# Moving the adaLN shift from a VectorE row add into a TensorE bias matmul on the transposed LayerNorm output, with its constants, DRAM rows and buffer renewals

A Trainium2 kernel in Tile, reviewed for correctness before it was run.

## The reference

~~~python
import math
import jax, jax.numpy as jnp
from jax import lax
import numpy as np
D_MODEL = 1024
BATCH = 1
SEQ = 512
DEPTH = 2
N_MIXERS = 2
N_Q_HEADS = 8
N_KV_HEADS = 2
HEAD_DIM = D_MODEL // N_Q_HEADS
Q_PER_KV = N_Q_HEADS // N_KV_HEADS
ROT_DIM = HEAD_DIM // 4
ROPE_THETA = 500000.0
WINDOW = 128
BLOCK = 128
D_RNN = 3 * D_MODEL // 2
N_RNN_BLOCKS = 16
RNN_BLOCK_W = D_RNN // N_RNN_BLOCKS
CONV_W = 4
CONV_LEFT = 2
LRU_C = 8.0
D_FF = 4 * D_MODEL
DN_ALPHA = (2.0 * DEPTH) ** 0.25
DN_BETA = (8.0 * DEPTH) ** -0.25
LN_EPS = 1e-5
ADA_INIT = 0.5
N_ATTN_LAYERS = (DEPTH + N_MIXERS - 1) // N_MIXERS
N_RNN_LAYERS = DEPTH // N_MIXERS
kernel_name = "hybrid_swa_rglru_adaln_deepnorm_encoder"
def layer_norm(x, g, b):
    xf = x.astype(jnp.float32)
    mu = jnp.mean(xf, axis=-1, keepdims=True)
    var = jnp.mean(jnp.square(xf - mu), axis=-1, keepdims=True)
    y = (xf - mu) * lax.rsqrt(var + LN_EPS)
    return (y * g.astype(jnp.float32) + b.astype(jnp.float32)).astype(x.dtype)
def ada_modulation(c, w, b):
    mod = jax.nn.silu(c) @ w + b
    shift, scale, gate = jnp.split(mod, 3, axis=-1)
    return shift[:, None, :], scale[:, None, :], gate[:, None, :]
def partial_rope(t, cos, sin):
    half = ROT_DIM // 2
    tr = t[..., :ROT_DIM].astype(jnp.float32)
    t1, t2 = tr[..., :half], tr[..., half:]
    cs, sn = cos[None, :, None, :], sin[None, :, None, :]
    rot = jnp.concatenate([t1 * cs - t2 * sn, t2 * cs + t1 * sn], axis=-1).astype(t.dtype)
    return jnp.concatenate([rot, t[..., ROT_DIM:]], axis=-1)
def windowed_gqa(h, w_in, w_out, sinks):
    B, S, _ = h.shape
    nblk = S // BLOCK
    qkv = h @ w_in
    q, k, v = jnp.split(qkv, [N_Q_HEADS * HEAD_DIM, (N_Q_HEADS + N_KV_HEADS) * HEAD_DIM], axis=-1)
    q = q.reshape(B, S, N_Q_HEADS, HEAD_DIM)
    k = k.reshape(B, S, N_KV_HEADS, HEAD_DIM)
    v = v.reshape(B, S, N_KV_HEADS, HEAD_DIM)
    pos = jnp.arange(S, dtype=jnp.float32)
    inv_freq = ROPE_THETA ** (-jnp.arange(0, ROT_DIM, 2, dtype=jnp.float32) / ROT_DIM)
    ang = pos[:, None] * inv_freq[None, :]
    cos, sin = jnp.cos(ang), jnp.sin(ang)
    q = partial_rope(q, cos, sin)
    k = partial_rope(k, cos, sin)
    qb = q.reshape(B, nblk, BLOCK, N_KV_HEADS, Q_PER_KV, HEAD_DIM)
    def band(t):
        tp = jnp.pad(t, ((0, 0), (BLOCK, BLOCK), (0, 0), (0, 0)))
        tb = tp.reshape(B, nblk + 2, BLOCK, N_KV_HEADS, HEAD_DIM)
        return jnp.concatenate([tb[:, :-2], tb[:, 1:-1], tb[:, 2:]], axis=2)
    kb, vb = band(k), band(v)
    scores = jnp.einsum("bnqhgd,bnjhd->bnhgqj", qb, kb,
                        preferred_element_type=jnp.float32) * (HEAD_DIM ** -0.5)
    blk = jnp.arange(nblk)[:, None, None] * BLOCK
    qpos = blk + jnp.arange(BLOCK)[None, :, None]
    kpos = blk - BLOCK + jnp.arange(3 * BLOCK)[None, None, :]
    valid = (jnp.abs(qpos - kpos) <= WINDOW) & (kpos >= 0) & (kpos < S)
    scores = jnp.where(valid[None, :, None, None], scores, -jnp.inf)
    sink = sinks.astype(jnp.float32).reshape(N_KV_HEADS, Q_PER_KV)[None, None, :, :, None, None]
    m = jnp.maximum(jnp.max(scores, axis=-1, keepdims=True), sink)
    p = jnp.exp(scores - m)
    denom = jnp.sum(p, axis=-1, keepdims=True) + jnp.exp(sink - m)
    probs = (p / denom).astype(v.dtype)
    o = jnp.einsum("bnhgqj,bnjhd->bnqhgd", probs, vb)
    o = o.reshape(B, S, N_Q_HEADS * HEAD_DIM)
    return o @ w_out
def centred_depthwise_conv(x, w, b):
    S = x.shape[1]
    xp = jnp.pad(x, ((0, 0), (CONV_LEFT, CONV_W - 1 - CONV_LEFT), (0, 0)))
    out = xp[:, 0:S] * w[0] + b
    for j in range(1, CONV_W):
        out = out + xp[:, j:j + S] * w[j]
    return out
def rg_lru(x, w_a, b_a, w_x, b_x, lam, reverse):
    B, S, _ = x.shape
    xb = x.reshape(B, S, N_RNN_BLOCKS, RNN_BLOCK_W)
    r = jax.nn.sigmoid((jnp.einsum("bsni,nij->bsnj", xb, w_a).reshape(B, S, D_RNN) + b_a).astype(jnp.float32))
    i = jax.nn.sigmoid((jnp.einsum("bsni,nij->bsnj", xb, w_x).reshape(B, S, D_RNN) + b_x).astype(jnp.float32))
    log_a = -LRU_C * r * jax.nn.softplus(-lam.astype(jnp.float32))
    a = jnp.exp(log_a)
    mult = jnp.sqrt(-jnp.expm1(2.0 * log_a))
    u = mult * (i * x.astype(jnp.float32))
    def combine(left, right):
        a_l, b_l = left
        a_r, b_r = right
        return a_l * a_r, a_r * b_l + b_r
    _, hs = lax.associative_scan(combine, (a, u), axis=1, reverse=reverse)
    return hs
def recurrent_block(h, w_in, conv_w, conv_b, w_a, b_a, w_x, b_x, lam, w_out):
    z = h @ w_in
    xr, gate = jnp.split(z, 2, axis=-1)
    xr = centred_depthwise_conv(xr, conv_w, conv_b)
    y = (rg_lru(xr, w_a[0], b_a[0], w_x[0], b_x[0], lam[0], reverse=False)
         + rg_lru(xr, w_a[1], b_a[1], w_x[1], b_x[1], lam[1], reverse=True))
    y = y.astype(h.dtype) * jax.nn.gelu(gate)
    return y @ w_out
def sq_relu_mlp(h, w1, w2):
    return jnp.square(jax.nn.relu(h @ w1)) @ w2
def setup_inputs(seed: int = 0) -> dict:
    key = jax.random.key(seed)
    ks = jax.random.split(key, 24)
    nrm = lambda k, shape, s: jax.random.normal(k, shape, jnp.float32) * s
    u = jax.random.uniform(ks[17], (N_RNN_LAYERS, 2, D_RNN), jnp.float32, 0.9, 0.999)
    s_lam = u ** (1.0 / LRU_C)
    lam = jnp.log(s_lam) - jnp.log1p(-s_lam)
    return {
        "x": nrm(ks[0], (BATCH, SEQ, D_MODEL), 1.0),
        "c": nrm(ks[1], (BATCH, D_MODEL), 1.0),
        "ada_w": nrm(ks[2], (DEPTH, 2, D_MODEL, 3 * D_MODEL), ADA_INIT * D_MODEL ** -0.5),
        "ada_b": nrm(ks[3], (DEPTH, 2, 3 * D_MODEL), 0.01),
        "ln_g": 1.0 + nrm(ks[4], (DEPTH, 2, D_MODEL), 0.02),
        "ln_b": nrm(ks[5], (DEPTH, 2, D_MODEL), 0.02),
        "attn_w_in": nrm(ks[6], (N_ATTN_LAYERS, D_MODEL, (N_Q_HEADS + 2 * N_KV_HEADS) * HEAD_DIM), D_MODEL ** -0.5),
        "attn_w_out": nrm(ks[7], (N_ATTN_LAYERS, N_Q_HEADS * HEAD_DIM, D_MODEL), DN_BETA * (N_Q_HEADS * HEAD_DIM) ** -0.5),
        "attn_sinks": nrm(ks[8], (N_ATTN_LAYERS, N_Q_HEADS), 1.0),
        "rnn_w_in": nrm(ks[9], (N_RNN_LAYERS, D_MODEL, 2 * D_RNN), D_MODEL ** -0.5),
        "rnn_conv_w": nrm(ks[10], (N_RNN_LAYERS, CONV_W, D_RNN), CONV_W ** -0.5),
        "rnn_conv_b": nrm(ks[11], (N_RNN_LAYERS, D_RNN), 0.01),
        "rnn_w_a": nrm(ks[12], (N_RNN_LAYERS, 2, N_RNN_BLOCKS, RNN_BLOCK_W, RNN_BLOCK_W), RNN_BLOCK_W ** -0.5),
        "rnn_b_a": nrm(ks[13], (N_RNN_LAYERS, 2, D_RNN), 0.01),
        "rnn_w_x": nrm(ks[14], (N_RNN_LAYERS, 2, N_RNN_BLOCKS, RNN_BLOCK_W, RNN_BLOCK_W), RNN_BLOCK_W ** -0.5),
        "rnn_b_x": nrm(ks[15], (N_RNN_LAYERS, 2, D_RNN), 0.01),
        "rnn_lam": lam,
        "rnn_w_out": nrm(ks[16], (N_RNN_LAYERS, D_RNN, D_MODEL), DN_BETA * D_RNN ** -0.5),
        "mlp_w1": nrm(ks[18], (DEPTH, D_MODEL, D_FF), D_MODEL ** -0.5),
        "mlp_w2": nrm(ks[19], (DEPTH, D_FF, D_MODEL), DN_BETA * D_FF ** -0.5),
    }
def reference(x, c, ada_w, ada_b, ln_g, ln_b, attn_w_in, attn_w_out, attn_sinks,
              rnn_w_in, rnn_conv_w, rnn_conv_b, rnn_w_a, rnn_b_a, rnn_w_x, rnn_b_x, rnn_lam,
              rnn_w_out, mlp_w1, mlp_w2):
    for i in range(DEPTH):
        j = i // N_MIXERS
        shift, scale, gate = ada_modulation(c, ada_w[i, 0], ada_b[i, 0])
        h = x * (1.0 + scale) + shift
        if i % N_MIXERS == 0:
            y = windowed_gqa(h, attn_w_in[j], attn_w_out[j], attn_sinks[j])
        else:
            y = recurrent_block(h, rnn_w_in[j], rnn_conv_w[j], rnn_conv_b[j], rnn_w_a[j], rnn_b_a[j],
                                rnn_w_x[j], rnn_b_x[j], rnn_lam[j], rnn_w_out[j])
        x = layer_norm(DN_ALPHA * x + (1.0 + gate) * y, ln_g[i, 0], ln_b[i, 0])
        shift, scale, gate = ada_modulation(c, ada_w[i, 1], ada_b[i, 1])
        y = sq_relu_mlp(x * (1.0 + scale) + shift, mlp_w1[i], mlp_w2[i])
        x = layer_norm(DN_ALPHA * x + (1.0 + gate) * y, ln_g[i, 1], ln_b[i, 1])
    return x
_drawn_inputs = setup_inputs
def setup_inputs(seed=0):
    import zlib
    import numpy as np
    out = dict(_drawn_inputs(seed))
    spreads = {}
    factors = {'attn_sinks': 8.0, 'rnn_conv_b': 3.113, 'rnn_b_a': 64.0, 'rnn_b_x': 30.086}
    for name, (base, spread) in spreads.items():
        noise = np.random.default_rng([zlib.crc32(name.encode()), seed]).standard_normal(out[name].shape)
        drawn = base * np.exp(spread * noise) if base else spread * noise
        out[name] = __import__('jax').numpy.asarray(drawn.astype(out[name].dtype))
    for name, factor in factors.items():
        out[name] = (out[name] * factor).astype(out[name].dtype)
    return out
~~~

## The kernel before

This version passed the check below.

Parts that the change does not touch are left out, as marked.

~~~python
import math
from contextlib import ExitStack, contextmanager
import numpy as np
import concourse.bass as bass
import concourse.tile as tile
from concourse import mybir
F32 = mybir.dt.float32
F32R = mybir.dt.float32r
AF = mybir.ActivationFunctionType
ALU = mybir.AluOpType
D = 1024
S = 512
KT = 8
TB = 4
NH = 8
D_RNN = 1536
D_FF = 4096
BW = 96
ALPHA = 4.0 ** 0.25
EPS = 1e-5
QSCALE = 128 ** -0.5
THETA = 500000.0
N_WQ = 8
N_ATTN = N_WQ + 2 + 2 + 8
N_MLP = 64
U_ATTN = 0
U_MLP0 = U_ATTN + N_ATTN
U_RNN = U_MLP0 + N_MLP
N_RNN = 24 + 8 + 12
U_MLP1 = U_RNN + N_RNN
N_UNITS = U_MLP1 + N_MLP
# ... lines 32 to 40 left out
GATE_BLOCKS = ((3, 0), (1, 2))
# ... lines 42 to 54 left out
def pack(inp):
# ... lines 56 to 73 left out
    W = np.zeros((N_UNITS, 128, 1024), x.dtype)
# ... lines 75 to 81 left out
    def mtile(w, m):
        return w.reshape(-1, 128, w.shape[1])[:, :, m * 128 : (m + 1) * 128].transpose(1, 0, 2).reshape(128, -1)
    def kpair(w, k, fh):
        return (
            w[k * 128 : (k + 2) * 128, fh * 512 : (fh + 1) * 512].reshape(2, 128, 512).transpose(1, 0, 2).reshape(128, 1024)
        )
    for i in range(2):
        W[N_WQ + 2 + i] = mtile(wi, 6 + i)
    for fh in range(2):
        for kp in range(4):
            W[N_WQ + 4 + fh * 4 + kp] = kpair(f["attn_w_out"][0], 2 * kp, fh)
    for layer, u0 in ((0, U_MLP0), (1, U_MLP1)):
        w1, w2 = f["mlp_w1"][layer], f["mlp_w2"][layer]
        for c in range(4):
            for m in range(8):
                W[u0 + c * 16 + m] = mtile(w1, c * 8 + m)
            for fh in range(2):
                for kp in range(4):
                    W[u0 + c * 16 + 8 + fh * 4 + kp] = kpair(w2, c * 8 + 2 * kp, fh)
    perm = rnn_perm()
    win = f["rnn_w_in"][0]
# ... lines 103 to 105 left out
    for i, s in enumerate(rnn_schedule()):
        u = U_RNN + i
        if s[0] == "xr":
            W[u] = mtile(wx, 3 * s[1] + s[2])
        elif s[0] == "gate":
            W[u] = mtile(wg, 3 * s[1] + s[2])
        elif s[0] == "g":
            for i, j in enumerate(GATE_BLOCKS[s[2]]):
                b = 4 * s[1] + j
# ... lines 115 to 120 left out
    out["W"] = W
    cols = [f["rnn_conv_w"][0][j][perm].reshape(12, 128).T for j in range(4)]
    cols.append(f["rnn_conv_b"][0][perm].reshape(12, 128).T)
    cols += [f["rnn_lam"][0][d][perm].reshape(12, 128).T for d in range(2)]
    out["rcols"] = np.ascontiguousarray(np.stack(cols, 1))
    gbias = [f[n][0][d].reshape(16, BW) for d in range(2) for n in ("rnn_b_a", "rnn_b_x")]
    gb = np.zeros((128, 16, 3), x.dtype)
    for b in range(16):
        for t in range(3):
            gb[:BW, b, t] = gbias[t][b]
            gb[BW:, b, t] = gbias[3][b, 32 * t : 32 * t + 32]
    out["gb"] = gb
    out["sinks"] = np.ascontiguousarray(np.broadcast_to(f["attn_sinks"][0], (128, NH)))
    inv = (THETA ** (-np.arange(0, 32, 2, dtype=np.float64) / 32)).astype(np.float32)
    ang = (np.arange(S, dtype=np.float32)[:, None] * inv[None]).astype(np.float64)
    cs, sn = np.cos(ang).T, np.sin(ang).T
    out["rope"] = np.tile(np.stack([np.concatenate([cs, cs]), np.concatenate([-sn, sn])], 1), (4, 1, 1)).astype(np.float32)
    q, kk = np.arange(128)[:, None], np.arange(384)[None]
    out["mask"] = np.where((kk >= q) & (kk <= q + 256), 0.0, -1e30).astype(np.float32)
    out["ident"] = np.eye(128, dtype=np.float32)
    return out
class Tile_:
    def __init__(self, kind, tag, n):
        self.kind, self.tag, self.n = kind, tag, n
        self.real, self.bank, self.ready = None, None, 0.0
    def __getitem__(self, key):
        return View(self, 0, 128, np.arange(self.n), ())[key]
class View:
    def __init__(self, tile_, p0, p1, cols, ops):
        self.tile, self.p0, self.p1, self.cols, self.ops = tile_, p0, p1, cols, ops
    @property
    def shape(self):
        return (self.p1 - self.p0,) + self.cols.shape
    def __getitem__(self, key):
        if not isinstance(key, tuple):
            key = (key,)
        a, b, _ = key[0].indices(self.p1 - self.p0)
        cols = self.cols[key[1:]] if len(key) > 1 else self.cols
        return View(self.tile, self.p0 + a, self.p0 + b, cols, self.ops + (("i", key),))
    def rearrange(self, pat, **kw):
        cols = self.cols.reshape(next(iter(kw.values())), -1)
        return View(self.tile, self.p0, self.p1, cols, self.ops + (("r", pat, kw),))
    def bitcast(self, dt):
        return View(self.tile, self.p0, self.p1, self.cols, self.ops + (("b", dt),))
    def partition_broadcast(self, n):
        return View(self.tile, self.p0, self.p1, self.cols, self.ops + (("pb", n),))
    def mask(self):
        g = 128 if self.tile.n > 2048 else -(-self.tile.n // 32)
        m = 0
        for c in np.unique(self.cols // g):
            m |= 1 << int(c)
        out = 0
        for q in range(self.p0 // 32, (self.p1 + 31) // 32):
            out |= m << (64 * q)
        return out
    def get(self):
        v = self.tile.real[:, :]
        for op in self.ops:
            if op[0] == "i":
                v = v[op[1]]
            elif op[0] == "r":
                v = v.rearrange(op[1], **op[2])
            elif op[0] == "pb":
                v = self.tile.real[0].partition_broadcast(op[1])
            else:
                v = v.bitcast(op[1])
        return v
class Op:
    __slots__ = ("eng", "fn", "args", "kw", "cost", "prio", "deps", "users", "ndep", "table", "psum", "end", "start", "idx", "nbytes", "ins", "lock")
TABLES = {"Exp": 1, "Tanh": 1, "Sigmoid": 2, "Sqrt": 3, "Gelu_apprx_tanh": 4}
class Program:
    N_PSUM = 8
    LATENCY = {"tensor": 200, "scalar": 140, "vector": 135, "gpsimd": 120, "sync": 950}
    def latency(self, a, b):
        if a == b and a != "sync":
            return {"tensor": 0, "vector": 128, "scalar": 85, "gpsimd": 102}[a]
        return self.LATENCY[a] + {"tensor": 80, "gpsimd": 30}.get(b, 0)
    def __init__(self):
        self.ops, self.hist, self.owner, self.offset = [], {}, {}, 0
        self.psum_left = {}
        for e in ("tensor", "scalar", "vector", "gpsimd", "sync"):
            setattr(self, e, Engine(self, e))
    def add(self, eng, fn, args, kw):
        writes, reads = [], []
        first = fn in ("matmul", "transpose", "memset", "partition_all_reduce")
        for i, a in enumerate(args):
            if isinstance(a, Tile_):
                raise TypeError
            if isinstance(a, View):
                (writes if first and i == 0 else reads).append(a)
        for k, a in kw.items():
            if isinstance(a, View):
                (writes if k in ("out", "accum_out") else reads).append(a)
                if k == "out" and "accum_op" in kw:
                    reads.append(a)
        op = Op()
        op.idx = len(self.ops)
        op.eng, op.fn, op.args, op.kw = eng, fn, args, kw
        op.prio = op.idx + self.offset
        op.deps, op.users = set(), []
        op.psum = {v.tile for v in reads + writes if v.tile.kind == "ps"}
        for t in op.psum:
            self.psum_left[t] = self.psum_left.get(t, 0) + 1
        for vs, wr in ((reads, False), (writes, True)):
            for v in vs:
                key = v.tile if v.tile.kind == "ps" else (v.tile.kind, v.tile.tag)
                m = v.tile[:, :].mask() if wr and kw.get("start") else v.mask()
                if self.owner.get(key) is not v.tile:
                    v.tile.before = {o for o, _, _ in self.hist.pop(key, ())}
                    self.owner[key] = v.tile
                op.deps |= v.tile.before
                h = self.hist.setdefault(key, [])
                keep = []
# ... lines 234 to 428 left out
    LAYOUT = (
# ... lines 430 to 440 left out
    def place(self, order, pools):
# ... lines 442 to 446 left out
        for i, what in enumerate(self.LAYOUT):
            if isinstance(what, int):
                pools["sb"].tile([128, what // 4], F32, tag=f"pad{i}", name=f"pad{i}")
            else:
                t = first[what]
                t.real = pools["sb"].tile([128, t.n], F32, tag=what, name=what)
    def real(self, a, pools):
# ... lines 454 to 456 left out
        if t.real is None:
# ... lines 458 to 460 left out
            t.real = pool.tile(shape, F32, tag=tag, name=tag)
# ... lines 462 to 467 left out
class Kernel:
# ... lines 469 to 499 left out
    def pair(self, name):
        t = self.region(name, 1024)
        return [t[:, 0:512], t[:, 512:1024]]
    def renew(self, kind, idx):
        n = {"hid": 512, "xb": 1024, "ex": 512, "w": 2048}[kind]
        for i in idx:
# ... lines 506 to 573 left out
    def mm3(self, out, l, r, start, stop):
# ... lines 575 to 578 left out
        mm(out, lhsT=ll, rhs=rh, start=False, stop=stop, skip_group_check=True)
    def split(self, src, hi, lo, f32=None):
        self.nc.scalar.copy(out=hi, in_=src)
        self.nc.vector.tensor_tensor(out=lo, in0=src, in1=hi.bitcast(F32), op=ALU.subtract)
# ... lines 583 to 594 left out
    P = dict(
        XO=(800, 300, 800),
        XE='vvv',
        GE='vvv',
        LE='vvv',
        LNM=(('AV',), ('AV',), ('AV',)),
        FILL=1,
        BV=1,
        BH=5,
        QE='aavavavava',
        PE='ava',
        BO=(0, 0, 100),
        CO=(-50, 150, 150),
        SM=('AV',),
        AM=('AV',),
        OM=('AV',),
        RM=('AV',),
# ... lines 612 to 614 left out
        NS=(5, 3, 5),
        TQ=(4, 4, 6),
        NE='vava',
        PO=-30,
        OO=30,
        VO=60,
        VP=0,
        QP=200,
        LO=(-60, -60, 0),
        MO=(0, -60, -60),
        RO=0,
        KW=(0, 0, 1),
        RATE=2,
        EO=(50, 150, 150),
        XV=(1, 1, 1),
        OWN=(0, 2, 3),
        SW=3,
    )
    ln_index = 0
    def par(self, key):
        return self.P[key][self.ln_index]
    @contextmanager
# ... lines 637 to 642 left out
    def bg(self, n=1):
        if self.P["FILL"]:
            self.fill()
        self.nc.offset += self.par("BO")
        for _ in range(n):
            if self.bgq:
                self.bgq.pop(0)()
        self.nc.offset -= self.par("BO")
    def flush_bg(self):
        while self.bgq:
            self.bg()
    def gemv_tasks(self, idx, part, acc, dst, sink_row=None, red=None, ap="vvvvvvvv"):
        nc = self.nc
        state = {}
        def load(k):
            def f():
# ... lines 659 to 662 left out
                if k == 0:
                    nc.gpsimd.memset(acc, 0.0)
                    nc.sync.dma_start(out=acc[0:1, :], in_=self.I["adab"][idx : idx + 1, part * D : (part + 1) * D])
                if k > 0:
                    raw, c = state.pop(k - 1), self.sc[:, k - 1 : k]
                    how = ap[k - 1]
                    if how != "v":
                        if how == "a":
                            nc.scalar.activation(out=raw, in_=raw, func=AF.Copy, scale=c)
                        else:
                            nc.vector.tensor_scalar(out=raw, in0=raw, scalar1=c, scalar2=None, op0=ALU.mult)
                        nc.gpsimd.dma_start(out=acc, in_=raw, accum_op=ALU.add)
                    else:
                        nc.vector.scalar_tensor_tensor(out=acc, in0=raw, scalar=c, in1=acc, op0=ALU.mult, op1=ALU.add)
            return f
        def reduce():
            for h in range(2):
                c = slice(h * 512, h * 512 + 512)
                if red == "pe":
                    p = self.ps()
                    self.nc.offset += self.P["RO"]
                    nc.tensor.matmul(p[:, :], lhsT=self.ones[:, :], rhs=acc[:, c], start=True, stop=True)
                    nc.scalar.copy(out=dst[:, c], in_=p[:, :])
                    self.nc.offset -= self.P["RO"]
                    continue
                t = dst[:, c] if dst is not None else red[h][:, :]
                nc.gpsimd.partition_all_reduce(t, acc[:, c], 128, bass.bass_isa.ReduceOp.add)
                if sink_row is not None:
                    nc.sync.dma_start(out=self.mods[sink_row][0:1, c], in_=t[0:1, :])
        return [load(k) for k in range(KT + 1)] + [reduce]
    def load_ln_rows(self, i):
        nc = self.nc
        nc.sync.dma_start(out=self.rows[1][:, :], in_=self.I["lng"][i].partition_broadcast(128))
        nc.sync.dma_start(out=self.rows[2][:, :], in_=self.I["lnb"][i].partition_broadcast(128))
    def mod_rows(self, shift, tmp):
        v = self.nc.vector
        r = self.rows
        v.scalar_tensor_tensor(out=tmp, in0=r[3][:, :], scalar=1.0, in1=r[2][:, :], op0=ALU.add, op1=ALU.mult)
        v.tensor_tensor(out=r[4][:, :], in0=shift, in1=tmp, op=ALU.add)
        v.scalar_tensor_tensor(out=r[3][:, :], in0=r[3][:, :], scalar=1.0, in1=r[1][:, :], op0=ALU.add, op1=ALU.mult)
        for i in (1, 2):
            self.nc.scalar.activation(out=r[i][:, :], in_=r[i][:, :], func=AF.Copy, scale=ALPHA)
    def evac(self, t, fh, psum, final, lo=0, hi=512, parts=1):
        nc = self.nc
        c0 = fh * 512
        xs = self.xb[t][:, c0 + lo : c0 + hi]
        urgent = final and fh
        self.nc.offset += 0 if urgent else self.par("EO")
        tmp = (self.ex[14 + (t & 1)] if urgent else self.ex[1 + 2 * (t & 1)])[:, lo:hi]
        nc.vector.scalar_tensor_tensor(
            out=tmp, in0=self.rows[0][:, c0 + lo : c0 + hi], scalar=1.0, in1=psum[:, lo:hi], op0=ALU.add, op1=ALU.mult
        )
        eng = nc.vector if urgent or self.par('XV') else nc.gpsimd
        eng.tensor_tensor(out=xs, in0=xs, in1=tmp, op=ALU.add)
        if final:
            if fh == 0:
                self.st[t] = self.small(f"st{t}", 12 * parts)
            w = 512 // parts
            for i in range(lo // w, hi // w):
                j = (fh * parts + i) * 6
                nc.vector.bn_stats(out=self.st[t][:, j : j + 6], in_=self.xb[t][:, c0 + i * w : c0 + i * w + w])
        self.nc.offset -= 0 if urgent else self.par("EO")
    def ln_block(self, t, last=False, parts=1):
        nc = self.nc
        v = nc.vector
        end = last and t == TB - 1
        near = last and t == TB - 2
        xs = self.xb[t][:, :]
        mv = self.small("mv", 8)
        v.bn_aggr(out=mv[:, 0:2], in_=self.st[t][:, :].rearrange("p (a b) -> p a b", a=2 * parts))
        nc.scalar.activation(out=mv[:, 2:3], in_=mv[:, 1:2], func=AF.Sqrt, bias=self.eps[:, 0:1])
        v.tensor_scalar(out=mv[:, 3:4], in0=mv[:, 1:2], scalar1=EPS, scalar2=None, op0=ALU.add)
        v.reciprocal(out=mv[:, 4:5], in_=mv[:, 2:3])
# ... lines 736 to 743 left out
        for fh in range(2):
            c = slice(fh * 512, fh * 512 + 512)
            xh = xs[:, c]
            u = self.ex[8 + 2 * (t & 1) + fh][:, :]
            h = self.ex[4 * (t & 1) + 2 * fh][:, :]
            if end or near and not fh:
                v.scalar_tensor_tensor(out=u, in0=xh, scalar=mu, in1=self.rows[1][:, c], op0=ALU.subtract, op1=ALU.mult)
                w = 256 if end and fh else 512
                for i in range(0, 512, w):
                    b = slice(fh * 512 + i, fh * 512 + i + w)
                    v.scalar_tensor_tensor(
                        out=h[:, i : i + w], in0=u[:, i : i + w], scalar=rstd, in1=self.rows[2][:, b], op0=ALU.mult, op1=ALU.add
                    )
                    nc.sync.dma_start(out=self.O[t * 128 : t * 128 + 128, b], in_=h[:, i : i + w])
            elif last:
                nc.scalar.activation(out=xh, in_=xh, func=AF.Identity, scale=rstd, bias=mv[:, 7:8])
                nc.gpsimd.tensor_tensor(out=u, in0=xh, in1=self.rows[1][:, c], op=ALU.mult)
                nc.gpsimd.tensor_tensor(out=h, in0=u, in1=self.rows[2][:, c], op=ALU.add)
                nc.sync.dma_start(out=self.O[t * 128 : t * 128 + 128, c], in_=h)
            else:
                nc.scalar.activation(out=xh, in_=xh, func=AF.Identity, scale=rstd, bias=mv[:, 7:8])
                (v if self.par("GE") == "v" else nc.gpsimd).tensor_tensor(out=u, in0=xh, in1=self.rows[3][:, c], op=ALU.mult)
                v.tensor_tensor(out=h, in0=u, in1=self.rows[4][:, c], op=ALU.add)
            if last:
                continue
            pt = self.ps()
            for j in range(4):
                nc.tensor.transpose(pt[:, j * 128 : j * 128 + 128], h[:, j * 128 : j * 128 + 128], self.ident[:, :])
            a = fh * 2048
            hv, lv = (x[:, a : a + 2048].rearrange("p (k n) -> p k n", k=4)[:, :, t * 128 : t * 128 + 128] for x in self.ht)
            pv = pt[:, :].rearrange("p (k n) -> p k n", k=4)
            if self.par("LE") == "v":
                self.split(pv, hv.bitcast(F32R), lv.bitcast(F32R))
            else:
                uv = u.rearrange("p (k n) -> p k n", k=4)
                nc.scalar.copy(out=hv.bitcast(F32R), in_=pv)
                nc.scalar.copy(out=uv, in_=pv)
                nc.gpsimd.tensor_tensor(out=lv.bitcast(F32R), in0=uv, in1=hv, op=ALU.subtract)
        if not last:
            self.nc.offset += self.par("XO")
            e = v if self.par("XE") == "v" else nc.gpsimd
            e.tensor_tensor(out=xs, in0=xs, in1=self.rows[1][:, :], op=ALU.mult)
            nc.gpsimd.dma_start(out=xs, in_=self.rows[2][:, :], accum_op=ALU.add)
            self.nc.offset -= self.par("XO")
    def warm_sqrt(self):
        s = self.small("warm", 1)
        self.nc.scalar.activation(out=s, in_=self.eps[:, 0:1], func=AF.Sqrt)
    def m_tiles(self, units, sink, nsplit):
        i = 0
# ... lines 793 to 807 left out
    bg_rate = 1
    def out_tiles(self, u0, npair, act, sink, tail, fine=False):
        us = [u0 + i for i in range(npair)]
        head = npair - tail
# ... lines 812 to 818 left out
        for kp in range(head):
            self.prep(us[kp], ahead=3)
            if tail or kp < head - 1:
                for i in range(2):
                    for t in range(TB):
                        k = 2 * kp + i
                        self.mm3(
                            tiles[t][:, :], act(k, t * 128, t * 128 + 128), self.W(us[kp], i * 512, i * 512 + 512), k == 0, False
                        )
            else:
# ... lines 829 to 856 left out
    def setup(self):
        nc, I = self.nc, self.I
        t = self.region
        self.rseq = rnn_schedule()
        self.sc = t("sc", 8)
        self.eps = t("eps", 1)
        self.ones = t("ones", 128)
        self.ab0 = t("ab0", 16)
        self.sinks = t("sinks", 8)
        self.rc = t("rc", 84)
        self.gb = t("gb", 48)
        self.s8 = t("s8", 48)
        self.st = {}
        self.mods = [Tile_("dr", f"mods{i}", 1024) for i in range(4)]
        cT, sg = self.small("cT", 8), self.small("sg", 8)
        nc.sync.dma_start(out=cT, in_=I["cT"])
        crow, one = self.rows[3][0:1, :], self.rows[4][0:1, 0:128]
        nc.sync.dma_start(out=crow, in_=I["crow"])
        nc.gpsimd.memset(one, 1.0)
        nc.gpsimd.memset(self.eps[:, :], EPS)
        nc.gpsimd.memset(self.ones[:, :], 1.0)
        nc.scalar.activation(out=sg, in_=cT, func=AF.Sigmoid)
        nc.vector.tensor_tensor(out=self.sc[:, :], in0=cT, in1=sg, op=ALU.mult)
        self.c_all = [self.ps(), self.ps()]
        for h, p in enumerate(self.c_all):
            nc.tensor.matmul(p[:, :], lhsT=one, rhs=crow[:, h * 512 : h * 512 + 512], start=True, stop=True)
    def late_consts(self):
        nc, I = self.nc, self.I
        nc.sync.dma_start(out=self.ident[:, :], in_=I["ident"])
        nc.sync.dma_start(out=self.sinks[:, :], in_=I["sinks"])
        nc.sync.dma_start(out=self.rows[2][:, :], in_=I["rope"].rearrange("p a b -> p (a b)"))
        nc.sync.dma_start(out=self.ex[12][:, 0:384], in_=I["mask"])
    def rope(self, heads, how):
        nc, v = self.nc, self.nc.vector
        n = 32 * len(heads)
        cos, sin = self.rows[2][:n, 0:512], self.rows[2][:n, 512:1024]
        pk, sw = self.rows[4][:n, 0:512], self.rows[4][:n, 512:1024]
        for i, (p, dst) in enumerate(heads):
            nc.scalar.copy(out=self.rows[4][32 * i : 32 * i + 32, 0:512], in_=p[0:32, :])
        for i, (p, dst) in enumerate(heads):
            if how[i] == "a":
                nc.scalar.copy(out=dst, in_=p[:, :])
            else:
                v.tensor_copy(out=dst, in_=p[:, :])
# ... lines 901 to 906 left out
    def attn(self):
        nc, I = self.nc, self.I
        v = nc.vector
        hid = self.hid
        order = [0, 5, 1, 2, 3, 4, 6, 7]
# ... lines 912 to 921 left out
        def Q(h, lo, hi):
            return self.ex[h][:, lo:hi]
        mask = self.ex[12][:, 0:384]
        cols = self.region("cols", 16)
        n_piece = [0]
        ab1 = self.small("ab1", 8)
        c_row = self.rows[0]
        def pieces(src):
            out = []
            for kk in range(4):
# ... lines 932 to 1050 left out
        def head(h):
# ... lines 1052 to 1069 left out
            for b, (s, j0) in enumerate(sv):
                nc.scalar.activation(out=s, in_=s, func=AF.Exp, bias=nm[:, b : b + 1], accum_out=den[:, b : b + 1])
            v.tensor_tensor(out=den, in0=den, in1=es, op=ALU.add)
            v.reciprocal(out=rd, in_=den)
            def transposes(b, s, j0):
                for i in range(s.shape[1] // 128):
# ... lines 1076 to 1078 left out
                    o = b * 128 - q_lo[j] + (256 if j == 3 else 0)
                    nc.tensor.transpose(pj[j][:, o : o + 128], s[:, i * 128 : i * 128 + 128], self.ident[:, :])
            def put(j):
                n = pt_n[j] if j else 512
                with self.later("PO"):
                    if self.P["PE"][min(j, 2)] == "a":
                        nc.scalar.copy(out=PT(h, j, n), in_=pj[j][:, :n])
                    else:
                        v.tensor_copy(out=PT(h, j, n), in_=pj[j][:, :n])
            for b in range(4):
                s, j0 = sv[b]
                if self.P["NE"][b] == "a":
                    nc.scalar.activation(out=s, in_=s, func=AF.Copy, scale=rd[:, b : b + 1])
                else:
                    v.tensor_scalar(out=s, in0=s, scalar1=rd[:, b : b + 1], scalar2=None, op0=ALU.mult)
# ... lines 1094 to 1098 left out
            for n, j in enumerate((1, 2, 0, 3)):
                cnt = 512 if j == 1 else pt_n[j]
                q0 = q_lo[j]
                nc.tensor.matmul(
                    o[:, q0 : q0 + cnt], lhsT=V(j, kv * 128, kv * 128 + 128), rhs=PT(h, j, cnt), start=n == 0, stop=n == 3, skip_group_check=True
                )
            with self.later("OO"):
# ... lines 1106 to 1109 left out
                self.own = more
            head(h)
            self.bg(self.P["BH"])
        self.load_ln_rows(0)
        self.renew("xb", range(TB))
        for t in range(TB):
            nc.sync.dma_start(out=self.xb[t][:, :], in_=I["x"][:, t, :])
            nc.scalar.activation(out=self.xb[t][:, :], in_=self.xb[t][:, :], func=AF.Copy, scale=ALPHA)
        self.flush_bg()
        self.renew("hid", [8, 9, 10, 12, 13, 14, 15])
        self.ht[1] = self.region("htl", 4096)
        self.modes = self.P["OM"]
        self.mod_rows(accv, r[4])
        self.keep_raw = 0
        self.warm_sqrt()
        self.out_tiles(uo, 4, OT, lambda t, p: self.evac(t, 0, p, True), 0)
        self.modes = self.par("LNM")
        self.out_tiles(uo + 4, 4, OT, self.last_sink(), self.par("TQ"))
        self.modes = ["AV"]
    def last_sink(self, last=False):
        def f(t, p, lo=0, hi=512):
            parts = 2 if last and t == TB - 1 else 1
            self.evac(t, 1, p, True, lo, hi, parts)
            if hi == 512:
                with self.later("LO"):
                    self.ln_block(t, last, parts)
        return f
    def mlp(self, u0, nsplit, last):
        nc = self.nc
        for c in range(4):
            b = u0 + c * 16
            def sink(u, p, b=b):
                self.nc.offset += self.par("MO")
                i = u - b
                r = self.ex[12 + (i & 1)]
                hi, lo = self.HID(i)
                nc.scalar.activation(out=r[:, :], in_=p[:, :], func=AF.Relu)
                nc.scalar.activation(out=hi, in_=r[:, :], func=AF.Square)
                q = self.ex[5 + 2 * (i & 1)]
                nc.vector.tensor_tensor(out=q[:, :], in0=r[:, :], in1=r[:, :], op=ALU.mult)
                nc.vector.tensor_tensor(out=lo, in0=q[:, :], in1=hi.bitcast(F32), op=ALU.subtract)
                self.nc.offset -= self.par("MO")
            self.m_tiles([b + m for m in range(8)], sink, nsplit if c == 0 else 0)
            fin = c == 3
            self.out_tiles(b + 8, 4, self.HID, lambda t, p: self.evac(t, 0, p, fin, parts=2 if last and fin and t == TB - 1 else 1), 0)
            if fin:
                self.warm_sqrt()
                self.modes = self.par("LNM")
                self.out_tiles(b + 12, 4, self.HID, self.last_sink(last=last), self.par("TQ") if not last else 4, fine=last)
                self.modes = ["AV"]
            else:
                self.out_tiles(b + 12, 4, self.HID, lambda t, p: self.evac(t, 1, p, False), 0)
    def load_mods(self, gate, shift, scale, ln, tmp):
        nc = self.nc
        self.load_ln_rows(ln)
        nc.sync.dma_start(out=self.rows[0][:, :], in_=self.mods[gate][0:1, :].partition_broadcast(128))
        if scale is not None:
            nc.sync.dma_start(out=self.rows[3][:, :], in_=self.mods[scale][0:1, :].partition_broadcast(128))
            nc.sync.dma_start(out=self.rows[4][:, :], in_=self.mods[shift][0:1, :].partition_broadcast(128))
            self.mod_rows(self.rows[4][:, :], tmp)
    def rnn_cols(self):
        nc, I = self.nc, self.I
        v = nc.vector
        nc.sync.dma_start(out=self.rc[:, :], in_=I["rcols"].rearrange("p a b -> p (a b)"))
        nc.sync.dma_start(out=self.gb[:, :], in_=I["gb"].rearrange("p a b -> p (a b)"))
        lam = self.rc[:, 60:84]
        e, s, s2, p, m = (self.ex[10][:, 24 * i : 24 * i + 24] for i in range(5))
        nc.scalar.activation(out=e, in_=lam, func=AF.Abs)
        nc.scalar.activation(out=e, in_=e, func=AF.Exp, scale=-1.0)
        v.tensor_scalar(out=s, in0=e, scalar1=2.0, scalar2=None, op0=ALU.add)
        v.reciprocal(out=s, in_=s)
        v.tensor_tensor(out=s, in0=s, in1=e, op=ALU.mult)
# ... lines 1182 to 1192 left out
    def rnn(self, nsplit):
        nc = self.nc
        v, gp, act = nc.vector, nc.gpsimd, nc.scalar
        ex, rows = self.ex, self.rows
        rc = self.rc
        NW = self.NW
        self.renew("ex", (1, 3, 5, 7, 8, 9))
        self.renew("hid", range(14, 16))
        xr = [self.hid[14][:, :], self.hid[15][:, :], ex[16][:, :]]
        XC = [ex[j] for j in (0, 2, 4)]
        XCH = [ex[j] for j in (1, 3, 5)]
        XCL = [ex[j] for j in (7, 8, 9)]
        GEL = [ex[j] for j in (6, 10, 11)]
        RI = {(i, j): self.rx[:, n * 512 : n * 512 + 512] for i in range(4) for j in range(3) for n in ((j * 3 + i) if i < 3 else 9 + j,)}
        TH = []
        A2 = [self.acc2[:, 0:512], self.acc2[:, 512:1024]]
        DH, DL = self.hid[12][:, :], self.hid[13][:, :]
        def Y(k, lo=0, hi=512):
# ... lines 1211 to 1215 left out
        def xr_tiles(g, ns):
            u0 = at["xr", g]
            self.m_tiles([u0 + i for i in range(3)], lambda u, p: act.copy(out=xr[u - u0], in_=p[:, :]), ns)
        def gate_tiles(g):
            u0 = at["gate", g]
            def sink(u, p):
                act.activation(out=gel(g, u - u0), in_=p[:, :], func=AF.Gelu_apprx_tanh)
# ... lines 1223 to 1261 left out
        def recur(g):
            for n, (d, j) in enumerate(items):
# ... lines 1264 to 1268 left out
                v.tensor_tensor(out=i, in0=i, in1=XC[j][:, :], op=ALU.mult)
                act.activation(out=th, in_=r, func=AF.Tanh, scale=sn)
                act.activation(out=r, in_=r, func=AF.Exp, scale=sp)
                act.activation(out=a2, in_=r, func=AF.Square)
                v.scalar_tensor_tensor(out=th, in0=a2, scalar=1.0, in1=th, op0=ALU.add, op1=ALU.mult)
            for n, (d, j) in enumerate(items):
                act.activation(out=TH[n], in_=TH[n], func=AF.Sqrt)
            for n, (d, j) in enumerate(items):
                r, i, th = RI[2 * d, j], RI[2 * d + 1, j], TH[n]
# ... lines 1278 to 1280 left out
                else:
# ... lines 1282 to 1285 left out
                    if g < 3:
                        nc.gpsimd.dma_start(out=f, in_=th, accum_op=ALU.add)
                    else:
                        v.tensor_tensor(out=f, in0=f, in1=th, op=ALU.add)
# ... lines 1290 to 1302 left out
        for g in range(4):
            if g < 3:
                xr_tiles(g + 1, 0)
            if g == 0:
                assert self.banned not in self.unit_slot.values()
                self.renew("w", [NW - 1])
                TH += [self.w[NW - 1][:, i * 512 : i * 512 + 512] for i in range(4)] + [ex[14][:, :], ex[15][:, :]]
            gates(g)
            if g < 3:
                gate_tiles(g)
            recur(g)
            if g < 3:
                conv(g + 1)
            if g == 2:
                gate_tiles(3)
                for j in range(3):
                    self.split(TH[2 * j], *Y(6 + j))
        self.load_mods(0, 1, 2, 2, self.acc2)
        self.banned = None
        self.renew("w", [NW - 1])
        self.free_w.append(NW - 1)
        self.renew("ex", (1, 3, 5, 7, 8, 9))
        self.out_tiles(at["out", 0], 6, Y, lambda t, p: self.evac(t, 0, p, True), 0)
        self.warm_sqrt()
        self.modes = self.par("LNM")
        self.out_tiles(at["out", 1], 6, Y, self.last_sink(), self.par("TQ"))
        self.modes = ["AV"]
    def build(self, stop=99):
        self.acc2 = self.region("acc2", 1024)[:, :]
        self.setup()
        self.attn()
        if stop == 1:
            return self.dump()
        accs, red = (self.acc2, self.rows[1][:, :]), self.ex[8:10]
        gemvs = [(1, 2, self.rows[0], None), (2, 1, self.rows[3], None), (2, 0, self.rows[4], None)]
        gemvs += [(2, 2, None, 0), (3, 0, None, 1), (3, 1, None, 2), (3, 2, None, 3)]
        for i, (idx, part, dst, row) in enumerate(gemvs):
            self.bgq += self.gemv_tasks(idx, part, accs[i % 2], dst, row, red)
        self.bgq.append(lambda: self.load_ln_rows(1))
        self.bgq.append(lambda: self.mod_rows(self.rows[4][:, :], self.acc2))
        self.bgq.append(self.rnn_cols)
        self.own = [self.big[i] for i in self.P["OWN"]]
        self.bg_rate = self.P["RATE"]
        self.ln_index = 1
        self.mlp(U_MLP0, self.P["NS"][0], False)
        assert not self.bgq
        self.keep_raw = 0
        if stop == 2:
            return self.dump()
        self.ln_index = 2
        self.modes = self.P["RM"]
        self.rnn(self.P["NS"][1])
        if stop == 3:
            return self.dump()
        self.renew("hid", range(14, 16))
        self.load_mods(3, None, None, 3, self.acc2)
        self.mlp(U_MLP1, self.P["NS"][2], True)
    def dump(self):
        for t in range(4):
            self.nc.sync.dma_start(out=self.O[t * 128 : t * 128 + 128, :], in_=self.xb[t][:, :])
def launch(nc, I, O, stop=99):
    k = Kernel(I, O)
    k.build(stop)
    with tile.TileContext(nc) as tc, ExitStack() as ctx:
        pools = {
            "sb": ctx.enter_context(tc.tile_pool(name="sb", bufs=1)),
            "ps": ctx.enter_context(tc.tile_pool(name="pp", bufs=1, space=bass.MemoryType.PSUM)),
            "dr": ctx.enter_context(tc.tile_pool(name="dr", bufs=1, space=bass.MemoryType.DRAM)),
# ... lines 1371 to 1373 left out
def kernel(**inputs):
    import concourse.bacc as bacc
    from concourse.bass_utils import run_bass_kernel_spmd
    arrays = pack(inputs)
    nc = bacc.Bacc("TRN2", target_bir_lowering=False, num_devices=1)
    I = {
        k: nc.dram_tensor(f"in_{k}", a.shape, mybir.dt.from_np(a.dtype), kind="ExternalInput").ap() for k, a in arrays.items()
    }
    O = nc.dram_tensor("out_y", (S, D), F32, kind="ExternalOutput").ap()
    launch(nc, I, O)
    r = run_bass_kernel_spmd(nc, [{f"in_{k}": a for k, a in arrays.items()}], core_ids=[0])
    return r.results[0]["out_y"].reshape(1, S, D)
~~~

## The change

The modulated LayerNorm output needs the per-feature bias `ln_b * (1 + scale) + shift`, which used to be a full-width VectorE add of `rows[4]` for every half block. The change drops that add. It builds the bias as four 128-wide rows per half, split into a rounded part and a remainder, and adds it in PSUM after the four transposes with one 36-row float32r matmul against a constant selector. Scale and shift go through DRAM rows so that they can be read back in the four-partition layout, and `ex[8]` and `ex[9]` are renewed around their new role.

~~~diff
--- before.py
+++ after.py
@@ -137,8 +137,13 @@
     out["rope"] = np.tile(np.stack([np.concatenate([cs, cs]), np.concatenate([-sn, sn])], 1), (4, 1, 1)).astype(np.float32)
     q, kk = np.arange(128)[:, None], np.arange(384)[None]
     out["mask"] = np.where((kk >= q) & (kk <= q + 256), 0.0, -1e30).astype(np.float32)
     out["ident"] = np.eye(128, dtype=np.float32)
+    out["lnb4"] = np.ascontiguousarray(out["lnb"].reshape(4, 2, 4, 128).transpose(0, 2, 1, 3).reshape(4, 4, 256))
+    sel = np.zeros((36, 512), np.float32)
+    for j in range(4):
+        sel[[j, 32 + j], j * 128 : j * 128 + 128] = 1.0
+    out["sel"] = sel
     return out
 class Tile_:
     def __init__(self, kind, tag, n):
         self.kind, self.tag, self.n = kind, tag, n
@@ -161,8 +166,10 @@
         cols = self.cols.reshape(next(iter(kw.values())), -1)
         return View(self.tile, self.p0, self.p1, cols, self.ops + (("r", pat, kw),))
     def bitcast(self, dt):
         return View(self.tile, self.p0, self.p1, self.cols, self.ops + (("b", dt),))
+    def quarters(self):
+        return View(self.tile, self.p0, self.p1, self.cols.reshape(2, -1)[:, :128], self.ops + (("q",),))
     def partition_broadcast(self, n):
         return View(self.tile, self.p0, self.p1, self.cols, self.ops + (("pb", n),))
     def mask(self):
         g = 128 if self.tile.n > 2048 else -(-self.tile.n // 32)
@@ -179,8 +186,10 @@
             if op[0] == "i":
                 v = v[op[1]]
             elif op[0] == "r":
                 v = v.rearrange(op[1], **op[2])
+            elif op[0] == "q":
+                v = v.rearrange("o (f j c) -> (o j) f c", f=2, j=4)
             elif op[0] == "pb":
                 v = self.tile.real[0].partition_broadcast(op[1])
             else:
                 v = v.bitcast(op[1])
@@ -693,16 +702,26 @@
     def load_ln_rows(self, i):
         nc = self.nc
         nc.sync.dma_start(out=self.rows[1][:, :], in_=self.I["lng"][i].partition_broadcast(128))
         nc.sync.dma_start(out=self.rows[2][:, :], in_=self.I["lnb"][i].partition_broadcast(128))
-    def mod_rows(self, shift, tmp):
-        v = self.nc.vector
+    def mod_rows(self, ln, shift, scale):
+        nc, v = self.nc, self.nc.vector
         r = self.rows
-        v.scalar_tensor_tensor(out=tmp, in0=r[3][:, :], scalar=1.0, in1=r[2][:, :], op0=ALU.add, op1=ALU.mult)
-        v.tensor_tensor(out=r[4][:, :], in0=shift, in1=tmp, op=ALU.add)
         v.scalar_tensor_tensor(out=r[3][:, :], in0=r[3][:, :], scalar=1.0, in1=r[1][:, :], op0=ALU.add, op1=ALU.mult)
         for i in (1, 2):
-            self.nc.scalar.activation(out=r[i][:, :], in_=r[i][:, :], func=AF.Copy, scale=ALPHA)
+            nc.scalar.activation(out=r[i][:, :], in_=r[i][:, :], func=AF.Copy, scale=ALPHA)
+        self.renew("ex", (8, 9))
+        sel, tmp = r[4][0:36, 0:512], [self.acc2[0:4, i * 256 : i * 256 + 256] for i in range(3)]
+        nc.sync.dma_start(out=sel, in_=self.I["sel"])
+        nc.scalar.copy(out=self.ex[9][0:36, :].bitcast(F32R), in_=sel)
+        nc.sync.dma_start(out=tmp[0], in_=self.I["lnb4"][ln])
+        for i, row in ((1, scale), (2, shift)):
+            nc.sync.dma_start(out=tmp[i].rearrange("p (f c) -> p f c", f=2), in_=self.mods[row][0:1, :].quarters())
+        v.scalar_tensor_tensor(out=tmp[1], in0=tmp[1], scalar=1.0, in1=tmp[0], op0=ALU.add, op1=ALU.mult)
+        v.tensor_tensor(out=tmp[2], in0=tmp[2], in1=tmp[1], op=ALU.add)
+        nc.gpsimd.memset(self.ex[8][0:36, 0:256], 0.0)
+        nc.scalar.copy(out=self.ex[8][0:4, 0:256].bitcast(F32R), in_=tmp[2])
+        v.tensor_tensor(out=self.ex[8][32:36, 0:256].bitcast(F32R), in0=tmp[2], in1=self.ex[8][0:4, 0:256], op=ALU.subtract)
     def evac(self, t, fh, psum, final, lo=0, hi=512, parts=1):
         nc = self.nc
         c0 = fh * 512
         xs = self.xb[t][:, c0 + lo : c0 + hi]
@@ -761,15 +780,16 @@
                 nc.gpsimd.tensor_tensor(out=h, in0=u, in1=self.rows[2][:, c], op=ALU.add)
                 nc.sync.dma_start(out=self.O[t * 128 : t * 128 + 128, c], in_=h)
             else:
                 nc.scalar.activation(out=xh, in_=xh, func=AF.Identity, scale=rstd, bias=mv[:, 7:8])
-                (v if self.par("GE") == "v" else nc.gpsimd).tensor_tensor(out=u, in0=xh, in1=self.rows[3][:, c], op=ALU.mult)
-                v.tensor_tensor(out=h, in0=u, in1=self.rows[4][:, c], op=ALU.add)
+                v.tensor_tensor(out=h, in0=xh, in1=self.rows[3][:, c], op=ALU.mult)
             if last:
                 continue
             pt = self.ps()
             for j in range(4):
                 nc.tensor.transpose(pt[:, j * 128 : j * 128 + 128], h[:, j * 128 : j * 128 + 128], self.ident[:, :])
+            bm, sel = self.ex[8][0:36, fh * 128 : fh * 128 + 128].bitcast(F32R), self.ex[9][0:36, :].bitcast(F32R)
+            nc.tensor.matmul(pt[:, :], lhsT=bm, rhs=sel, start=False, stop=True, skip_group_check=True)
             a = fh * 2048
             hv, lv = (x[:, a : a + 2048].rearrange("p (k n) -> p k n", k=4)[:, :, t * 128 : t * 128 + 128] for x in self.ht)
             pv = pt[:, :].rearrange("p (k n) -> p k n", k=4)
             if self.par("LE") == "v":
@@ -866,9 +886,9 @@
         self.rc = t("rc", 84)
         self.gb = t("gb", 48)
         self.s8 = t("s8", 48)
         self.st = {}
-        self.mods = [Tile_("dr", f"mods{i}", 1024) for i in range(4)]
+        self.mods = [Tile_("dr", f"mods{i}", 1024) for i in range(6)]
         cT, sg = self.small("cT", 8), self.small("sg", 8)
         nc.sync.dma_start(out=cT, in_=I["cT"])
         crow, one = self.rows[3][0:1, :], self.rows[4][0:1, 0:128]
         nc.sync.dma_start(out=crow, in_=I["crow"])
@@ -1118,9 +1138,11 @@
         self.flush_bg()
         self.renew("hid", [8, 9, 10, 12, 13, 14, 15])
         self.ht[1] = self.region("htl", 4096)
         self.modes = self.P["OM"]
-        self.mod_rows(accv, r[4])
+        for row, src in ((4, r[3]), (5, accv)):
+            nc.sync.dma_start(out=self.mods[row][0:1, :], in_=src[0:1, :])
+        self.mod_rows(0, 5, 4)
         self.keep_raw = 0
         self.warm_sqrt()
         self.out_tiles(uo, 4, OT, lambda t, p: self.evac(t, 0, p, True), 0)
         self.modes = self.par("LNM")
@@ -1158,16 +1180,15 @@
                 self.out_tiles(b + 12, 4, self.HID, self.last_sink(last=last), self.par("TQ") if not last else 4, fine=last)
                 self.modes = ["AV"]
             else:
                 self.out_tiles(b + 12, 4, self.HID, lambda t, p: self.evac(t, 1, p, False), 0)
-    def load_mods(self, gate, shift, scale, ln, tmp):
+    def load_mods(self, gate, shift, scale, ln):
         nc = self.nc
         self.load_ln_rows(ln)
         nc.sync.dma_start(out=self.rows[0][:, :], in_=self.mods[gate][0:1, :].partition_broadcast(128))
         if scale is not None:
             nc.sync.dma_start(out=self.rows[3][:, :], in_=self.mods[scale][0:1, :].partition_broadcast(128))
-            nc.sync.dma_start(out=self.rows[4][:, :], in_=self.mods[shift][0:1, :].partition_broadcast(128))
-            self.mod_rows(self.rows[4][:, :], tmp)
+            self.mod_rows(ln, shift, scale)
     def rnn_cols(self):
         nc, I = self.nc, self.I
         v = nc.vector
         nc.sync.dma_start(out=self.rc[:, :], in_=I["rcols"].rearrange("p a b -> p (a b)"))
@@ -1316,13 +1337,13 @@
             if g == 2:
                 gate_tiles(3)
                 for j in range(3):
                     self.split(TH[2 * j], *Y(6 + j))
-        self.load_mods(0, 1, 2, 2, self.acc2)
+        self.load_mods(0, 1, 2, 2)
         self.banned = None
         self.renew("w", [NW - 1])
         self.free_w.append(NW - 1)
-        self.renew("ex", (1, 3, 5, 7, 8, 9))
+        self.renew("ex", (1, 3, 5, 7))
         self.out_tiles(at["out", 0], 6, Y, lambda t, p: self.evac(t, 0, p, True), 0)
         self.warm_sqrt()
         self.modes = self.par("LNM")
         self.out_tiles(at["out", 1], 6, Y, self.last_sink(), self.par("TQ"))
@@ -1332,15 +1353,16 @@
         self.setup()
         self.attn()
         if stop == 1:
             return self.dump()
+        self.renew("ex", (8, 9))
         accs, red = (self.acc2, self.rows[1][:, :]), self.ex[8:10]
-        gemvs = [(1, 2, self.rows[0], None), (2, 1, self.rows[3], None), (2, 0, self.rows[4], None)]
+        gemvs = [(1, 2, self.rows[0], None), (2, 1, self.rows[3], 4), (2, 0, None, 5)]
         gemvs += [(2, 2, None, 0), (3, 0, None, 1), (3, 1, None, 2), (3, 2, None, 3)]
         for i, (idx, part, dst, row) in enumerate(gemvs):
             self.bgq += self.gemv_tasks(idx, part, accs[i % 2], dst, row, red)
         self.bgq.append(lambda: self.load_ln_rows(1))
-        self.bgq.append(lambda: self.mod_rows(self.rows[4][:, :], self.acc2))
+        self.bgq.append(lambda: self.mod_rows(1, 5, 4))
         self.bgq.append(self.rnn_cols)
         self.own = [self.big[i] for i in self.P["OWN"]]
         self.bg_rate = self.P["RATE"]
         self.ln_index = 1
@@ -1354,9 +1376,10 @@
         self.rnn(self.P["NS"][1])
         if stop == 3:
             return self.dump()
         self.renew("hid", range(14, 16))
-        self.load_mods(3, None, None, 3, self.acc2)
+        self.load_mods(3, None, None, 3)
+        self.renew("ex", (8, 9))
         self.mlp(U_MLP1, self.P["NS"][2], True)
     def dump(self):
         for t in range(4):
             self.nc.sync.dma_start(out=self.O[t * 128 : t * 128 + 128, :], in_=self.xb[t][:, :])
~~~

## The check

The check is the build for the chip, then a run in the instruction-level simulator with its race detector on. The run must end, and the outputs must be finite and agree with the reference within bounds. The ways it can end:

A. it passes
B. a data race: two accesses to the same memory (SBUF, PSUM or DRAM) that nothing orders, a PSUM bank conflict among them
C. a semaphore race: a wait that different increments can meet, or an increment or clear that is not ordered with a wait and can change what the wait sees
D. deadlock or hang: instructions wait on each other for ever, whether the build finds the cycle, the simulator stops, or the run times out
E. NaN or inf turns up in an output or on the way
F. wrong values: finite, but they differ from the reference by more than the check allows
G. a read of memory that was never written or still holds another tile's data, or an access out of bounds
H. the build refuses the kernel: no space, an operand or instruction that the hardware rules do not allow, or a check of the builder such as low-precision accumulation
I. the chip stops the program with an error

## The review, before the run

**PSUM accumulation (most doubtful).** Per half, `ln_block` writes one bank with four instructions, `nc.tensor.transpose(pt[:, j * 128 : j * 128 + 128], ...)`. It then runs `nc.tensor.matmul(pt[:, :], lhsT=bm, rhs=sel, start=False, stop=True, skip_group_check=True)`. This adds only where the written-bit is set.

`pt` is 512 fp32 columns, exactly one 2 KiB bank. The Trainium skill's "PSUM — Partial Sum Buffer" says a first-of-group write clears the bits of the whole bank in the quadrants it writes, then sets only its own columns. It calls packed transposes that all carry that flag harmless "because nothing accumulates"; here something does.

The transposes take no `start` argument. They already overwrite recycled banks whose bits earlier full-width matmuls set, so each must open its own group. With four openers in order:
- after j=0, bits are set on 0..127;
- after j=1, only on 128..255;
- after j=2, only on 256..383;
- after j=3, only on 384..511.

The bias matmul then adds on 384..511 and overwrites 0..383 with the bare bias. If the scheduler permutes the transposes, a different quarter survives. Three quarters of `ht`, 768 of 1024 features, would lose `xhat * g * (1 + scale)`. All three non-final norms do this, 24 matmuls in all. Values stay finite, and `skip_group_check=True` turns off the check that might have objected. The result is safe only if an fp32 transpose leaves the other columns' bits set, and no visible line shows that.

**float32r producers.** `ex[8]` gets `nc.gpsimd.memset(self.ex[8][0:36, 0:256], 0.0)` as plain F32, while the matmul reads it as F32R. Rows 4..31 and 36-row padding have no other writer. `sel` is copied through ScalarE into an F32R view, and `renew` separates F32 from F32R uses of a tag. That suggests a builder rule on producers, so the memset could be refused.

**DRAM view.** `"o (f j c) -> (o j) f c"` merges a size-1 `o` with strided `j`. It works if size-1 dims are ignored. `quarters()` reports columns 0..127 and 512..639 to the dependency masks though it reads all 1024. Writers are full rows or 512-wide halves, so every one still overlaps.

**Algebra and layout.** `lnb4` is [ln, j, f·c], and `bm[j, p]` is bias[fh·512 + j·128 + p]. `sel` puts it in columns j·128..j·128+127 from rows j and 32+j. This matches the transposed layout. `tmp[2]` = shift + (1 + scale)·ln_b, as before. The remainder row keeps precision.

**Buffers.**
- `r[3]` is sent to `mods[4]` before mod_rows overwrites it; the write-after-read is recorded.
- `mods[4]` and `mods[5]` are rewritten by the gemv sinks after the first norm's reads, with overlapping masks.
- `red` is a slice taken after `self.renew("ex", (8, 9))`. The gemv tasks precede `mod_rows(1, 5, 4)` in `bgq`, so the renewal there orders old and new tiles.
- In the RNN, XCL's uses of `ex[8]` and `ex[9]` are traced before `load_mods`, and the later renewal drops 8 and 9, so the bias survives.
- The MLP uses ex 1, 3, 5, 7, 12..15. The non-final norm no longer writes `u`, so bias and selector are undisturbed.
- Before, `tmp` was `r[4]` in the attention call of `mod_rows` and `acc2` in the other two; `r[4]` no longer has to hold the bias, and in attention the shift in `acc2` is sent to `mods[5]` first.

**Uninitialised reads.** Rows 0..35 of both operands are fully written over the columns read.

**Partition rules.** The subtraction's inputs both start at partition 0 and its output at 32, a quadrant start.

**Semaphores and races.** Tile generates every wait. The new matmul is a write to `pt` after the transposes, and the split reads it afterwards.

The place least to be trusted is the `start=False` matmul behind four separate transposes.

A 24%, B 2%, C 1%, D 3%, E 1%, F 46%, G 2%, H 20%, I 1%

Forecast: F

## The result

The version gave wrong values.

~~~text
output 0 (1, 512, 1024): relative error 8.010e-01 (under 2e-2 is asked for); farthest at (0, 375, 681): -0.2629876732826233 for -5.075376033782959
~~~

## The repair

A later version passed the same check. Against the failing version:

~~~diff
--- before.py
+++ after.py
@@ -428,18 +428,21 @@
         return order
     def emit(self, nc, tc, pools):
         fix = lambda a: self.real(a, pools)
         with tc.manual_schedule():
             order = self.schedule()
             self.place(order, pools)
             for op in order:
                 args = [fix(a) for a in op.args]
                 kw = {k: fix(a) for k, a in op.kw.items()}
+                if op.fn == "transpose" and kw:
+                    op.ins = nc.tensor.matmul(args[0], lhsT=args[1], rhs=args[2], is_transpose=True, stop=False, skip_group_check=True, **kw)
+                    continue
                 op.ins = getattr(getattr(nc, op.eng), op.fn)(*args, **kw)
     LAYOUT = (
         [128, "hth", "htl", "rows", "acc2", "exa", "exb", "exc"]
         + [f"ex{i}" for i in (1, 3, 5, 7, 8, 9, 14, 15, 16)]
         + [f"raw{i}" for i in range(4)]
         + [192]
         + [f"w{i}" for i in range(6)]
         + [f"xb{i}" for i in range(4)]
         + [192]
@@ -780,19 +783,19 @@
                 nc.gpsimd.tensor_tensor(out=h, in0=u, in1=self.rows[2][:, c], op=ALU.add)
                 nc.sync.dma_start(out=self.O[t * 128 : t * 128 + 128, c], in_=h)
             else:
                 nc.scalar.activation(out=xh, in_=xh, func=AF.Identity, scale=rstd, bias=mv[:, 7:8])
                 v.tensor_tensor(out=h, in0=xh, in1=self.rows[3][:, c], op=ALU.mult)
             if last:
                 continue
             pt = self.ps()
             for j in range(4):
-                nc.tensor.transpose(pt[:, j * 128 : j * 128 + 128], h[:, j * 128 : j * 128 + 128], self.ident[:, :])
+                nc.tensor.transpose(pt[:, j * 128 : j * 128 + 128], h[:, j * 128 : j * 128 + 128], self.ident[:, :], start=j == 0)
             bm, sel = self.ex[8][0:36, fh * 128 : fh * 128 + 128].bitcast(F32R), self.ex[9][0:36, :].bitcast(F32R)
             nc.tensor.matmul(pt[:, :], lhsT=bm, rhs=sel, start=False, stop=True, skip_group_check=True)
             a = fh * 2048
             hv, lv = (x[:, a : a + 2048].rearrange("p (k n) -> p k n", k=4)[:, :, t * 128 : t * 128 + 128] for x in self.ht)
             pv = pt[:, :].rearrange("p (k n) -> p k n", k=4)
             if self.par("LE") == "v":
                 self.split(pv, hv.bitcast(F32R), lv.bitcast(F32R))
             else:
                 uv = u.rearrange("p (k n) -> p k n", k=4)
~~~

## Which parts matter

Each of these was run through the same check:

- only the part of the repair at lines 437 to 437 (from `op.ins = getattr(getattr(nc, op.eng), op.fn)(*args, **kw)`) of the failing version: gave wrong values, as before

## Why

Each half block of a non-final norm fills one PSUM bank. `pt` is 512 fp32 columns, which is 2 KiB. Four transposes write 128 columns each, and then the bias arrives through `nc.tensor.matmul(pt[:, :], lhsT=bm, rhs=sel, start=False, stop=True, skip_group_check=True)`. That matmul adds where the written-bit of a column is set and overwrites where it is clear.

The transposes are issued as `nc.tensor.transpose(pt[:, j * 128 : j * 128 + 128], h[:, j * 128 : j * 128 + 128], self.ident[:, :])`, with no flag, so each appears to open a group of its own. By the Trainium skill's page "PSUM — Partial Sum Buffer", an opening write clears the bits, not the data, of the whole bank in every quadrant it writes, then sets only its own columns.

With h[128, 128] every transpose writes all four quadrants. In code order the set columns are 0..127, then 128..255, then 256..383, then 384..511. When the bias matmul runs, only the last quarter still has its bits. There it adds. In the other 384 columns it replaces the transposed `xh * rows[3]` with the bare bias. An order that ends with another of the four would spare that one's quarter.

Both halves lose three quarters, so 768 of 1024 features of `ht` become the same for every token. This happens in three norms of four blocks and two halves, 24 bias matmuls. The bias matmul does not write the residual in `xb` and the bare bias is finite, so the output stays finite, but the projections work on a wrong input. The tool reports relative error 8.010e-01 against a bound of 2e-2.

In the repair, `start=j == 0` lets only the first transpose open a group. The other three find their bits clear, overwrite and set them. All 512 columns are then set, and the bias matmul adds everywhere.

The new branch in `emit` serves this flag: a transpose with keyword arguments is emitted as a `matmul` with `is_transpose=True`, which carries `start`. Transposes without keywords, such as those of the attention probabilities, are emitted as before.

The flag has a second effect. `add` widens a write's mask to the whole tile `if wr and kw.get("start")`. The opening transpose therefore overlaps the other three in the dependency history, where the four had disjoint masks before. The opener has to stay first, since running later it would clear bits already set. The lines that turn masks into edges are left out.

The `emit` branch alone gave wrong values, as before. That agrees with the code: no printed transpose has keywords there, so for them `and kw` is never true. The `start=j == 0` line alone is not run; it would hand `start` to `nc.tensor.transpose`, whose acceptance of it is not shown. The two parts passed together, and they cure the arithmetic rather than silence the check.

The failing run does not show which quarter survived in each bank. The reported position (0, 375, 681) does not tell, because at least one MLP and one more norm lie between each of these norms and the output. That the plain `transpose` call opens a group is inferred from the repair, not read from its source. The share of `stop=False` and `skip_group_check=True` on the transposes was not tested separately.

## On a chip

It would do harm on trn2. The Trainium skill's page "PSUM — Partial Sum Buffer" reports, as measured, that an opening matmul clears the bits of the whole bank in the quadrants it writes and that a later non-opening matmul then overwrites without any error. That the plain transpose call carries the opening flag is inferred from the repair.

## The review in hindsight

The review named the cause and the letter. The deciding step was to follow the written-bits through the four transposes: "The bias matmul then adds on 384..511 and overwrites 0..383 with the bare bias." It also argued from the code that the transposes must open groups, since they already overwrite recycled banks, and it saw that the approval of packed transposes it quoted covers only the case where nothing accumulates.

Its main side suspicion did not come true. It gave 20% to a refused build, and named the plain F32 `memset` that feeds an F32R matmul operand as something that could be refused. The build accepted it, and the repaired version keeps that line and passes.

One point was overlooked: the printed line in `add` that tests `kw.get("start")` widens the mask of an opening write to the whole tile. The transposes pass no `start`, so the kernel's own scheduler gave them disjoint masks. That line shows that the kernel's framework already knew what an opening write touches, and it would have supported the forecast.

## What to carry to other kernels

When a matmul with `start=False` is added behind writes that used to stand alone, trace the written-bits of the whole bank write by write. Where several writes open groups in the same bank and quadrants, check that no later matmul is meant to accumulate onto columns whose bits a following opener has cleared. The repair here lets only the first write open, and that write must then be ordered before the others. Check transposes too, since they may open groups even when no flag appears at the call. The repair here is for fp32 transposes: on trn2 a transpose of 1- or 2-byte elements clears the bank's bits whatever its flag, and a bf16- or fp8-output one was measured not to set its own, so the same flag should not be expected to mend it. With `skip_group_check=True`, a comparison with the reference may be the one thing that shows the loss.
